# A change to a kernel

A Trainium2 kernel in Tile. Each change is traced through the code before it is run; then its result is given, and at the end why.

## The inputs

From the reference program:

~~~python
D_MODEL = 1024
BATCH = 1
SEQ = 512
DEPTH = 1
DEC_BATCH = 8
DEC_SEQ = 1
PAST_LEN = 4096
PAGE_SIZE = 128
RET_HEADS = 4
RET_DK = 128
RET_DV = 128
GDN_HEADS = 4
GDN_DK = 128
GDN_DV = 128
CONV_W = 4
D_FF = 2816
CHUNK = 64
ROPE_BASE = 10000.0
EPS = 1e-6
RET_QK = RET_HEADS * RET_DK
RET_V = RET_HEADS * RET_DV
GDN_QK = GDN_HEADS * GDN_DK
GDN_V = GDN_HEADS * GDN_DV
CONV_DIM = 2 * GDN_QK + GDN_V
SPLITS = (RET_QK, RET_QK, RET_V, RET_V, CONV_DIM, GDN_V, GDN_HEADS, GDN_HEADS, D_MODEL, D_MODEL)
D_IN = sum(SPLITS)
kernel_name = "hybrid_retention_gdn_macaron_step"
_drawn_inputs = setup_inputs
def setup_inputs(seed: int = 0) -> dict:
    key = jax.random.key(seed)
    ks = iter(jax.random.split(key, 40))
    f32 = jnp.float32
    L = DEPTH
    def nrm(shape, scale):
        return scale * jax.random.normal(next(ks), shape, f32)
    def gain(n):
        return 1.0 + nrm((L, n), 0.02)
    return {
        "x_prompt": nrm((BATCH, SEQ, D_MODEL), 1.0),
        "x_sample": nrm((DEC_BATCH, DEC_SEQ, D_MODEL), 1.0),
        "state_ret": nrm((L, DEC_BATCH, RET_HEADS, RET_DK, RET_DV), 0.1),
        "state_gdn": nrm((L, DEC_BATCH, GDN_HEADS, GDN_DK, GDN_DV), 0.1),
        "state_conv": nrm((L, DEC_BATCH, CONV_W - 1, CONV_DIM), 1.0),
        "ffn1_pre_g": gain(D_MODEL),
        "ffn1_post_g": gain(D_MODEL),
        "ffn1_w_gate": nrm((L, D_MODEL, D_FF), D_MODEL ** -0.5),
        "ffn1_w_up": nrm((L, D_MODEL, D_FF), D_MODEL ** -0.5),
        "ffn1_w_down": nrm((L, D_FF, D_MODEL), D_FF ** -0.5),
        "mix_pre_g": gain(D_MODEL),
        "mix_post_g": gain(D_MODEL),
        "w_in": nrm((L, D_MODEL, D_IN), D_MODEL ** -0.5),
        "ret_norm_g": gain(RET_V),
        "gdn_conv_w": nrm((L, CONV_W, CONV_DIM), CONV_W ** -0.5),
        "gdn_a_log": jnp.log(jax.random.uniform(next(ks), (L, GDN_HEADS), f32, 1.0, 16.0)),
        "gdn_dt_bias": nrm((L, GDN_HEADS), 0.5),
        "gdn_norm_g": gain(GDN_DV),
        "w_ret_branch": nrm((L, RET_V, D_MODEL), RET_V ** -0.5),
        "w_gdn_branch": nrm((L, GDN_V, D_MODEL), GDN_V ** -0.5),
        "w_out": nrm((L, D_MODEL, D_MODEL), D_MODEL ** -0.5),
        "ffn2_pre_g": gain(D_MODEL),
        "ffn2_post_g": gain(D_MODEL),
        "ffn2_w_gate": nrm((L, D_MODEL, D_FF), D_MODEL ** -0.5),
        "ffn2_w_up": nrm((L, D_MODEL, D_FF), D_MODEL ** -0.5),
        "ffn2_w_down": nrm((L, D_FF, D_MODEL), D_FF ** -0.5),
    }
def setup_inputs(seed=0):
    import zlib
    import numpy as np
    out = dict(_drawn_inputs(seed))
    spreads = {}
    factors = {'ffn1_post_g': 3.809,
     'mix_post_g': 10.763,
     'ret_norm_g': 19.582,
     'gdn_norm_g': 25.565,
     'ffn2_pre_g': 17.769,
     'ffn2_post_g': 34.286}
    for name, (base, spread) in spreads.items():
        noise = np.random.default_rng([zlib.crc32(name.encode()), seed]).standard_normal(out[name].shape)
        drawn = base * np.exp(spread * noise) if base else spread * noise
        out[name] = __import__('jax').numpy.asarray(drawn.astype(out[name].dtype))
    for name, factor in factors.items():
        out[name] = (out[name] * factor).astype(out[name].dtype)
    return out
~~~

## The kernel

This version passes the check below. Parts that the changes do not touch are left out, as marked.

~~~python
import numpy as np
import concourse.bass as bass
import concourse.tile as tile
from concourse import mybir
from contextlib import ExitStack
F32 = mybir.dt.float32
F32R = mybir.dt.float32r
AF = mybir.ActivationFunctionType
ALU = mybir.AluOpType
AX = mybir.AxisListType
PSUM = bass.MemoryType.PSUM
DRAM = bass.MemoryType.DRAM
P = 128
D = 1024
KD = D // P
SEQ = 512
DEC = 8
TOK = SEQ + DEC
FF = 2816
KF = FF // P
H = 4
# ... lines 22 to 26 left out
HC = TOK // 2
HALVES = ((0, HC), (HC, HC))
BRANCH_HALVES = ((0, 256), (256, TOK - 256))
PIECES, PW = 3, -(-HC // 3)
PIECE_AT = [i * (HC - PW) // (PIECES - 1) for i in range(PIECES)]
KH = KD // 2
PAD = CONV_W - 1
TURN = 48
WARM = 11
RAW_BUFS, SPLIT_BUFS, AHEAD = 2, 9, 2
SUM_LAG = 6
SLOTS = 68
RET_WAIT = 5
# ... lines 40 to 45 stand in the diff
    ("decode_gdn", 0): {1: 8, 2: 2},
    ("down_operands", 0): {9: -3},
    ("down_operands", 1): {5: -1},
    ("finish_head", 1): {3: 1},
    ("finish_head", 2): {1: 2},
# ... lines 51 to 62 left out
    ("gdn_head", 6): {0: 3},
    ("gdn_head", 7): {0: 3},
    ("leads", 0): {0: 3},
    ("post", 0): {1: 2, 2: -1},
    ("post", 1): {0: 3, 1: -3, 3: -3, 9: 2},
    ("post", 3): {0: 5, 1: -7, 2: 1},
    ("post", 4): {9: 2},
    ("pre_rms", 0): {0: 10},
    ("pre_rms", 1): {0: 3, 1: 4},
    ("pre_rms", 2): {0: -1, 1: 3},
    ("pre_rms", 3): {0: -1, 1: 3},
    ("pre_rms", 4): {0: -1, 1: 3},
    ("pre_rms", 5): {0: -1, 1: 3},
    ("pre_rms", 6): {0: -1, 1: 3},
    ("pre_rms", 7): {0: -1, 1: 3},
    ("second", 12): {3: 3},
# ... lines 79 to 88 left out
RQ, RK, RV, RG, CQ, CK, CV, GZ, GR, GG, GAB = range(11)
STATES_FROM = (RG, 3)
def proj_order():
    order = [(GAB, 0)]
    for group in ((CK, CQ, CV), (RQ, RK, RV), (RG,), (GZ,)):
        order += [(kind, h) for h in range(H) for kind in group]
    for kind in (GR, GG):
        order += [(kind, m) for m in range(KD)]
    return order
# ... lines 98 to 104 stand in the diff
            if d in (0, KD - 1):
                out += rest + [(f"dn{f}", d, 0, 8)]
            else:
                out += rest
# ... lines 109 to 118 left out
def stream(first):
    at = []
    for m in range(first, KF):
        for i, (_, _, place) in enumerate(SEVEN):
            if m == KF - 1 and i == 4:
                place = 6.5
            at.append((7 * m + place, m, i))
    return [(m, i) for _, m, i in sorted(at)]
class Both:
    def __init__(self, a, b):
        self.lists, self.n = (a, b), KF - KD
    def __len__(self):
        a, b = self.lists
# ... lines 132 to 137 stand in the diff
        nc = tc.nc
        pool = lambda name, **kw: ctx.enter_context(tc.tile_pool(name=name, **kw))
        self.cpool = pool("const", bufs=1)
        self.big = pool("big", bufs=SLOTS)
        self.raw = pool("raw", bufs=RAW_BUFS)
        self.whl = pool("whl", bufs=SPLIT_BUFS)
        self.wk = pool("wk", bufs=2)
        self.sm = pool("small", bufs=8)
        self.ps = pool("ps", bufs=8, space=PSUM)
        self.dram = pool("scratch", bufs=1, space=DRAM)
        self.n = 0
        self.unit_list = units()
        self.group, g, pairs = [], -1, {}
        for u in self.unit_list:
            if u[0] not in ("seven", "down7"):
                g += 1
                self.group.append(g)
                continue
            if u[0:3] not in pairs:
                g += 1
                pairs[u[0:3]] = g
            self.group.append(pairs[u[0:3]])
        self.group.append(g + 1)
        self.first_of = {}
# ... lines 162 to 167 stand in the diff
        self.freed = []
        self.sums_due = []
        self.hold_sums, self.pairs_upto = False, 0
        self.rooted = False
        self.ahead = 0
        self.tasks = []
        self.spawned = {}
        self.hold = False
        self.leads = 0
        self.now = 0
    def spawn(self, gen):
        key = gen.__name__
        nth = self.spawned.get(key, 0)
        self.spawned[key] = nth + 1
        later = LATER.get((key, nth), {})
        self.tasks.append([self.now + later.get(0, 0), gen, later, 0])
    def tick(self):
        self.now += 1
        self.add_sums()
        self.prefetch()
        for t in list(self.tasks):
            if t[0] <= self.now:
                try:
# ... lines 191 to 194 left out
                    t[0] = self.now + max(steps, 1)
                except StopIteration:
                    self.tasks.remove(t)
    def finish(self):
        while self.tasks:
            self.tick()
    def name(self, s):
        self.n += 1
        return f"{s}_{self.n}"
    def slot(self, name, shape=(P, TOK), dt=F32):
        return self.big.tile(list(shape), dt, tag="b", name=self.name(name))
    def work(self, tag, n):
        bufs = {"t": 2, "s": 2, "u": 3, "v": 1, "q": 2, "c": 1}.get(tag, 1)
        return self.wk.tile([P, n], F32, tag=tag, name=self.name(tag), bufs=bufs)
    def small(self, name, shape):
        return self.sm.tile(list(shape), F32, tag="s", name=self.name(name))
    def const(self, name, shape):
        return self.cpool.tile(list(shape), F32, name=self.name(name))
# ... lines 213 to 216 left out
    def load_to(self, j):
        nc, a = self.nc, self.a
        while self.raw_next < min(self.group[min(j, len(self.unit_list))] + RAW_BUFS, self.group[-1]):
            u = self.unit_list[self.first_of[self.raw_next]]
            if u[0] == "seven":
                w, m = a[f"gu{u[1]}"], u[2]
                s1, s3, a22 = self.begun.pop((u[1], m), None) or self.begin_pair(u[1], m)
                t = self.raw.tile([P, KD, P], F32, tag="raw", name=self.name("raw"))
                nc.sync.dma_start(out=t, in_=w[2 * m])
                t = [t[:, 0:KH], s3, None, a22, t[:, KH:KD], s1, None]
            elif u[0] == "down7":
                t = []
                for d in (u[2], u[2] + 1):
                    raw = self.raw.tile([P, KD, P], F32, tag="raw", name=self.name("raw"))
                    nc.sync.dma_start(out=raw, in_=a[f"dn{u[1]}"][d, :, 0:KD, :])
                    t += [raw[:, 0:KH], raw[:, KH:KD]]
# ... lines 233 to 238 left out
    def begin_pair(self, f, m, lag=SUM_LAG):
        dma, w = self.nc.sync.dma_start, self.a[f"gu{f}"]
        s1, s3, a22 = (self.slot(x, (P, KH, P)) for x in ("s1", "s3", "a22"))
        dma(out=s3, in_=w[2 * m, :, 0:KH])
        dma(out=s1, in_=w[2 * m + 1, :, 0:KH])
        dma(out=a22, in_=w[2 * m + 1, :, KH:KD])
        g = self.group[self.unit_list.index(("seven", f, m, 0))]
        self.sums_due.append((self.now + lag, g, s3, w[2 * m + 1, :, 0:KH]))
        self.sums_due.append((self.now + lag, g, s1, w[2 * m + 1, :, KH:KD]))
        return s1, s3, a22
    def add_sums(self, upto=-1):
        while self.sums_due and (self.sums_due[0][0] <= self.now and not self.hold_sums or self.sums_due[0][1] <= upto):
            _, _, out, term = self.sums_due.pop(0)
# ... lines 252 to 254 left out
    def prefetch(self, force=False, most=9):
        if self.hold and not force:
            return
        free = SPLIT_BUFS + sum(1 for t in self.freed if force or t + 2 <= self.now)
        last = self.split_next + most
        while self.split_next < min(last, len(self.unit_list)):
            j = self.split_next
            seven = self.cost(j) == 1
            if self.unit_list[j][0] == "seven" and (self.hold_sums or j >= self.pairs_upto) and not force:
                break
            ahead = 8 if seven and self.ahead else self.ahead
            ahead += j > 0 and not seven and self.unit_list[j - 1][0] == "down7"
            if self.unit_list[j][0][:2] == "dn" and self.unit_list[j][1] == KD - 1:
                ahead += 2
            if j >= self.use_next + ahead or self.slots_used + self.cost(j) > free:
                break
            if self.unit_list[j][0] == "down7":
                self.split_down7(j)
            elif seven:
                self.split_seven(j)
            else:
                nk = self.unit_list[j][3] - self.unit_list[j][2]
                self.split(j, [slice(0, nk)])
            self.load_to(self.split_next)
# ... lines 279 to 281 left out
    def split(self, j, parts):
        if j not in self.split_done:
            self.load_to(j)
            nk = self.unit_list[j][3] - self.unit_list[j][2]
            self.split_done[j] = tuple(self.whl.tile([P, nk, P], F32R, tag="w", name=self.name("w" + t)) for t in ("hi", "lo"))
            self.started(j)
        t = self.loaded[self.group[j]]
        hi, lo = self.split_done[j]
        if self.unit_list[j][0:2] == ("win", 0):
            t, hi, lo = (z[:, :, 0:GATE_COLS] for z in (t, hi, lo))
            self.split_done[j] = (hi, lo)
        for ks in parts:
            self.nc.scalar.copy(hi[:, ks], t[:, ks])
            self.nc.vector.tensor_tensor(lo[:, ks], t[:, ks], hi[:, ks].bitcast(F32), ALU.subtract)
    def split_seven(self, j):
# ... lines 297 to 303 left out
        if i == s2:
            t[s2] = self.slot("s2", (P, KH, P))
            nc.vector.scalar_tensor_tensor(out=t[s2], in0=t[5], scalar=-1.0, in1=t[0], op0=ALU.mult, op1=ALU.subtract)
        w = self.whl.tile([P, 2, KH, P], F32R, tag="w", name=self.name("w7"))
        self.split_done[j] = (w[:, 0], w[:, 1])
        self.started(j)
        nc.scalar.copy(w[:, 0], t[i])
        nc.vector.tensor_tensor(w[:, 1], t[i], w[:, 0].bitcast(F32), ALU.subtract)
        if i == 4:
            t[s4] = self.slot("s4", (P, KH, P))
            nc.vector.tensor_tensor(t[s4], t[4], t[s2], ALU.subtract)
    def split_down7(self, j):
# ... lines 316 to 322 left out
            tt(a11, a11, a22, ALU.add)
            tt(a12, a12, a11, ALU.add)
        src = (a11, a12, a22, a11, a21, a22, a12)[i]
        w = self.whl.tile([P, 2, KH, P], F32R, tag="w", name=self.name("w7"))
        self.split_done[j] = (w[:, 0], w[:, 1])
# ... lines 328 to 342 stand in the diff
        mm = self.nc.tensor.matmul
        ps = ps[0 : hi.shape[2]]
        mm(ps, hi[:, k, :], xh, start=first, stop=False, skip_group_check=more)
        mm(ps, hi[:, k, :], xl, start=False, stop=False, skip_group_check=more)
        mm(ps, lo[:, k, :], xh, start=False, stop=last, skip_group_check=more)
    def product(self, ws, xs, name, release=1, halves=HALVES):
        ps = [self.dbank(name, n) for _, n in halves]
        steps = [(w, i, k) for w, ks in ws for i, k in enumerate(ks)]
        last = len(steps) - 1
        for s, (w, i, k) in enumerate(steps):
            for hf in range(2):
                while len(xs[hf]) <= k:
# ... lines 355 to 361 stand in the diff
        count = 0
        steps = [None] * len(jobs)
        for hf in range(2):
            n = HALVES[hf][1]
# ... lines 366 to 369 left out
            for j, s in order:
                if steps[j] is None:
                    steps[j] = [(w, i, k) for w, ks in jobs[j]() for i, k in enumerate(ks)]
                w, i, k = steps[j][s]
                while len(xs[hf]) <= k:
                    self.tick()
                if ps[j] is None:
# ... lines 377 to 379 left out
                if hf and (last or steps[j][s + 1][0] is not w):
                    self.release()
# ... lines 382 to 386 left out
    def root(self, ps, n, scale, plus=None):
        m = self.small("ms", [P, n])
        if plus is None:
# ... lines 390 to 401 left out
        for c, c0 in enumerate(PIECE_AT):
# ... lines 403 to 406 left out
    def rstd(self, acc, scale, wait, plus, split=False):
        ps = self.bank("ss")
        self.sums(ps, acc, PIECES)
        _, r = self.root(ps, PIECES, scale, plus)
        if split:
            yield 1
            self.prefetch(True, 1)
            wait -= 1
        yield wait
        return self.spread(r)
    def x_tiles(self):
        return [[self.slot("x", (P, 2, HC)) for _ in range(KH)] for _ in range(2)]
    def x_of(self, k, hf):
        if self.x_whole is not None:
            return self.x_whole[k][:, hf * HC : (hf + 1) * HC]
        return self.x[hf][k // 2][:, k % 2]
    def split_x(self, k, hf, gcol):
        nc = self.nc
        c0, n = HALVES[hf]
# ... lines 426 to 428 left out
        hi, lo = t[:, 0], t[:, 1]
        nc.scalar.activation(hi, x, AF.Copy, scale=g)
        nc.vector.scalar_tensor_tensor(out=lo, in0=x, scalar=g, in1=hi.bitcast(F32), op0=ALU.mult, op1=ALU.subtract)
        return hi, lo
    def square_sum(self, acc, src, hf, first, eng):
        nc = self.nc
        n = HALVES[hf][1]
        if first:
            nc.scalar.activation(acc, src, AF.Square)
        else:
            sq = self.work("s", n)
            nc.scalar.activation(sq, src, AF.Square)
            eng.tensor_tensor(acc, acc, sq, ALU.add)
    def square(self, k, hf, eng):
        c0, n = HALVES[hf]
        x, out = self.x_of(k, hf), self.sq[k][:, c0 : c0 + n]
        if eng is self.nc.scalar:
            eng.activation(out, x, AF.Square)
        else:
            eng.tensor_tensor(out, x, x, ALU.mult)
    def pre_rms(self, xs, r, plus):
        nc = self.nc
        self.sq = sq = [self.slot("sq") for _ in range(KD)]
        for hf in range(2):
            for k in range(KD):
# ... lines 454 to 461 stand in the diff
        yield from self.inverse_rms(sq[0], r, plus)
    def inverse_rms(self, acc, r, plus, held=False):
        nc = self.nc
        ps = self.bank("ss")
        self.sums(ps, acc, 2 * PIECES)
        m, s = self.root(ps, 2 * PIECES, 1.0 / D)
        if plus is not None:
            nc.vector.tensor_scalar(plus[0:PW], m[0:PW], EPS, None, ALU.mult)
        self.rooted = True
# ... lines 471 to 475 left out
        for hf, (c0, n) in enumerate(HALVES):
# ... lines 477 to 479 left out
            else:
                nc.scalar.copy(out[:, c0 : c0 + n], pb)
                if held:
                    yield 1
        for hf, (c0, n) in enumerate(HALVES):
            r[hf] = out[:, c0 : c0 + n]
        self.hold_sums = False
    def post_last(self, pairs, acc, sq, hf, plus):
# ... lines 488 to 495 left out
        if sq is not None:
# ... lines 497 to 500 left out
            self.sums(ps, sq, PIECES)
        _, r = self.root(ps, PIECES, 1.0 / D, plus)
        banks = []
        def begin(upto):
            while len(banks) < upto:
                banks.append(self.dbank("xo", HC))
# ... lines 507 to 514 left out
        for i in range(half):
# ... lines 516 to 520 left out
            if hf and i < half // 2:
                for z in range(2):
                    k = 2 * i + z
                    mm(banks[k], self.ident, t[:, z], start=False, stop=True, skip_group_check=True)
                    nc.scalar.copy(x[:, z], banks[k])
# ... lines 526 to 531 left out
    def post(self, y, acc, hf, gnext, xs, r, plus, plus_next):
        nc = self.nc
        c0, n = HALVES[hf]
        cs = slice(c0, c0 + n)
# ... lines 536 to 538 left out
        if not hf:
            self.rooted = False
            self.leads = 0
            self.spawn(self.pre_rms(xs, r, plus_next))
        lag = 2
        for k in range(KD + lag):
            if k < KD:
                t = self.work("t", n)
                nc.vector.tensor_tensor(t, y[k][:, cs], r2, ALU.mult)
                xk = self.x_of(k, hf)
                nc.gpsimd.tensor_tensor(xk, xk, t, ALU.add)
            if k >= lag:
                xs[hf].append(self.split_x(k - lag, hf, gnext))
            if not hf and k == 1 and self.split_next < self.use_next + 2:
                self.prefetch(True, 1)
            yield 1
        if not hf:
            self.prefetch(True, 2)
    def down_pair(self, rest, F, done, load_x):
# ... lines 558 to 568 left out
        for i in range(7):
            self.product7(DOWN7, F, "dn", banks, i)
            if i == 0:
                v["p"] = self.work("u", HC)
                nc.scalar.copy(v["p"], banks[a])
            elif i == 1:
                add(0, 0, v["p"], banks[r11])
            elif i == 3:
                v["u"] = self.work("u", HC)
                nc.scalar.copy(v["u"], banks[a])
                if load_x:
                    load_x()
            elif i == 4:
                v["qs"] = self.work("q", HC)
                nc.scalar.copy(v["qs"], banks[q])
                v["qu"] = self.work("c", HC)
                tt(v["qu"], banks[q], v["u"], ALU.subtract)
                add(1, 0, v["qu"], banks[r21])
            elif i == 5:
                v["v"] = self.work("u", HC)
                nc.scalar.copy(v["v"], banks[a])
                v["qv"] = self.work("v", HC)
                tt(v["qv"], v["qs"], banks[a], ALU.subtract)
                add(1, 1, v["qv"], banks[r22])
            elif i == 6:
                add(0, 1, v["v"], banks[r12])
    def down(self, xin, pieces, gpost, gnext, held, plus=None, plus_next=None, x_from=None, seven=None):
# ... lines 596 to 598 left out
        xs, r = [[], []], [None, None]
        begun = set()
        pairs = [[], []]
        def evac(d, hf, ps):
            c0, n = HALVES[hf]
            if gnext is not None:
                while len(y) <= d:
                    y.append(self.slot("y"))
                out = y[d][:, c0 : c0 + n]
            else:
                while len(pairs[hf]) <= d // 2:
                    pairs[hf].append(self.slot("yp", (P, 2, HC)))
                out = pairs[hf][d // 2][:, d % 2]
            sq = None
            if gnext is None and hf and d == KD - 1:
                sq = self.work("s", n)
                nc.scalar.activation(sq, ps, AF.Square)
# ... lines 616 to 619 left out
            if d == KD - 1 and gnext is None:
                self.spawn(self.post_last(pairs, acc[hf], sq, hf, plus))
            elif d == KD - 1:
                self.spawn(self.post(y, acc[hf], hf, gnext, xs, r, plus, plus_next))
        def job():
            ws, k = [], 0
            for cnt in pieces:
                ws.append((self.next_unit(), range(k, k + cnt)))
                k += cnt
            return ws
# ... lines 630 to 634 left out
        for d in range(0 if seven is None else KD, KD - held):
            if d == 2 and x_from is not None:
# ... lines 637 to 652 left out
    def first_units(self, xs, name, groups):
        n = sum(len(g) for g in groups)
        ws, banks = [None] * n, [[None, None] for _ in range(n)]
        early = [self.slot("early") for _ in range(n // 2)]
        for hf, (c0, cols) in enumerate(HALVES):
            for group in groups:
                ps = {}
                for k in range(KD):
                    for j in group:
                        if ws[j] is None:
                            ws[j] = self.next_unit()
                        while len(xs[hf]) <= k:
                            self.tick()
                        if j not in ps:
                            ps[j] = self.dbank(name, cols)
                        self.passes(ws[j], k, xs[hf][k], ps[j], k == 0, k == KD - 1)
                    if len(group) > 1 or k % 2:
                        self.tick()
# ... lines 671 to 677 stand in the diff
                        self.nc.scalar.copy(banks[j][0], ps[j][rows])
                if hf:
                    self.leads += 1
        return banks
    def begin_pairs(self, f):
        for m in range(PLAIN[f], PLAIN[f] + 2):
# ... lines 684 to 690 stand in the diff
        tt, stt = nc.vector.tensor_tensor, nc.vector.scalar_tensor_tensor
        for k in range(KH):
            x11, x12, x21, x22 = (self.x_of(z, hf) for z in (k, k + KH) for hf in range(2))
            g1, g2 = (self.vec[:, gcol + z : gcol + z + 1] for z in (k, k + KH))
            ta, tb = self.slot("ta", (P, 2, HC)), self.slot("tb", (P, 2, HC))
            d = self.slot("xd", (P, 2, HC))
            nc.scalar.activation(d[:, 0], x22, AF.Copy, scale=g2)
            tt(d[:, 1], x11, x12, ALU.subtract)
            stt(out=ta[:, 1], in0=x12, scalar=g1, in1=d[:, 0], op0=ALU.mult, op1=ALU.subtract)
# ... lines 700 to 705 stand in the diff
                nc.scalar.copy(hi, t)
                tt(lo, t, hi.bitcast(F32), ALU.subtract)
                for z in range(2):
                    F[names[z]].append((hi[:, z], lo[:, z]))
            F["B11"].append(xs[0][k])
            F["B21"].append(xs[0][k + KH])
            F["B22"].append(xs[1][k + KH])
            if f == 1 and not k:
                while not self.rooted:
                    yield 0
            elif f == 1 and k == 1:
                while r[1] is None:
                    yield 0
                yield 2
            elif f == 1 and k == KH - 2:
                self.pairs_upto = 2 * PLAIN[1] - LEAD + 2
            yield 2
        self.pairs_upto = len(self.unit_list)
    def product7(self, table, F, name, banks, i):
        b, tokens = table[i][:2]
        w = self.next_unit()
        new = banks[b] is None
        if new:
            banks[b] = self.dbank(name, HC)
        for k in range(KH):
            while len(F[tokens]) <= k:
                self.tick()
            self.passes(w, k, F[tokens][k], banks[b], new and k == 0, k == KH - 1, not new)
            if k % 2:
                self.tick()
        self.release(1)
    def ffn(self, plain, xs, r, gpre, gpost, gnext, plus, plus_next, x_from):
# ... lines 738 to 741 left out
        D = {x: [] for x in ("B11", "B21", "B22", "T1", "T3", "N", "T4")}
# ... lines 743 to 749 left out
        def split_h(h):
            hh = self.slot("hh", (P, TOK), F32R)
            hl = self.slot("hl", (P, TOK), F32R)
            nc.scalar.copy(hh, h)
            yield 1
            tt(hl, h, hh.bitcast(F32), ALU.subtract)
            for hf, (c0, n) in enumerate(HALVES):
                rest[hf].append((hh[:, c0 : c0 + n], hl[:, c0 : c0 + n]))
        def hidden(m, pg, pu):
            h = self.slot("h")
            while r[0] is None or r[1] is None:
                yield 0
            ts = [self.work("t", HC) for _ in range(2)]
            for hf in range(2):
                tt(ts[hf], pg[hf], r[hf], ALU.mult)
            yield 1
            ss = [self.work("s", HC) for _ in range(2)]
            for hf in range(2):
                nc.scalar.activation(ss[hf], ts[hf], AF.Silu)
            yield 1
            for hf, (c0, n) in enumerate(HALVES):
                tt(h[:, c0 : c0 + n], pu[hf], ss[hf], ALU.mult)
            yield from made(m, h)
        def pair(m):
# ... lines 774 to 776 left out
            def at(i):
                a, b, c = banks
                if i == 0:
                    v["p1"] = self.work("u", HC)
                    nc.scalar.copy(v["p1"], a)
                elif i == 1:
                    v["q"] = self.work("q", HC)
                    nc.scalar.copy(v["q"], c)
                elif i == 2:
                    v["u"] = self.work("u", HC)
                    nc.scalar.copy(v["u"], a)
                elif i == 3:
                    v["c21"] = self.work("c", HC)
                    tt(v["c21"], c, v["u"], ALU.subtract)
                elif i == 4:
# ... lines 792 to 794 left out
                    self.spawn(first(t))
                elif i == 5:
                    v["c22"] = self.work("v", HC)
                    tt(v["c22"], v["q"], a, ALU.subtract)
                else:
                    t = self.work("t", HC)
                    tt(t, a, r[1], ALU.mult)
                    self.spawn(second(t))
# ... lines 803 to 815 left out
            return banks, at
        self.spawn(self.token_factors(xs, r, gpre, F, 1 if x_from is self.a["xT"] else 2))
        if x_from is self.a["xT"]:
            lead = self.front(xs, r)
            self.spawn(hidden(0, *lead[0:2]))
            half = [None, None]
            def up(j, hf, ps):
                half[hf] = ps
                if hf:
                    self.spawn(hidden(1, lead[2], half))
# ... lines 826 to 831 stand in the diff
                    yield from hidden(j // 2, *lead[j : j + 2])
            self.spawn(leads())
            done = 2
        for m in range(done, plain):
            pg = self.product([(self.next_unit(), range(KD))], xs, "g")
            pu = self.product([(self.next_unit(), range(KD))], xs, "u")
            if m < plain - 1:
                self.spawn(hidden(m, pg, pu))
        while r[0] is None or r[1] is None:
            self.tick()
        pairs = {}
        for n, (m, i) in enumerate(stream(plain)):
            if n == 3:
                self.spawn(hidden(plain - 1, pg, pu))
            if m not in pairs:
                pairs[m] = pair(m)
            banks, at = pairs[m]
            self.product7(SEVEN, F, "sv", banks, i)
            at(i)
        def parts(src, name):
            t = self.slot(name, (P, 2, HC), F32R)
            nc.scalar.copy(t[:, 0], src)
            tt(t[:, 1], src, t[:, 0].bitcast(F32), ALU.subtract)
            return t[:, 0], t[:, 1]
        def down_operands():
            while len(rest[1]) < SPLIT_H[1] - SPLIT_H[0] or len(late) < KF - SPLIT_H[1] + SPLIT_H[0]:
# ... lines 858 to 862 left out
            for k in range(KD):
                for hf, (c0, n) in enumerate(HALVES):
                    first8[hf].append(parts(late[k][:, c0 : c0 + n], "hp"))
                yield 2
            for k in range(KH):
                D["B11"].append(first8[0][k])
                D["B21"].append(first8[0][k + KH])
                D["B22"].append(first8[1][k + KH])
                x1, x2 = late[k], late[k + KH]
                x11, x12, x21, x22 = x1[:, 0:HC], x1[:, HC:TOK], x2[:, 0:HC], x2[:, HC:TOK]
                ta, tb = self.slot("ta", (P, 2, HC)), self.slot("tb", (P, 2, HC))
                tt(ta[:, 1], x12, x22, ALU.subtract)
                tt(tb[:, 0], ta[:, 1], x11, ALU.subtract)
                tt(tb[:, 1], x21, tb[:, 0], ALU.add)
                tt(ta[:, 0], x11, x12, ALU.subtract)
                yield 1
                for t, names in ((tb, ("N", "T4")), (ta, ("T1", "T3"))):
                    hi, lo = self.slot("th", (P, 2, HC), F32R), self.slot("tl", (P, 2, HC), F32R)
                    nc.scalar.copy(hi, t)
                    tt(lo, t, hi.bitcast(F32), ALU.subtract)
                    for z in range(2):
                        D[names[z]].append((hi[:, z], lo[:, z]))
                    yield 1
        self.spawn(down_operands())
        return self.down(first8, (8, 7, 7), gpost, gnext, 1, plus, plus_next, x_from, (rest, first8, D))
    def run(self):
# ... lines 889 to 903 left out
        for k in range(KD):
            self.lead_w.append(self.slot("leadw", (P, LEAD * P)))
            nc.sync.dma_start(out=self.lead_w[k], in_=a["lead"][:, k])
            self.x_whole.append(self.slot("x"))
# ... lines 908 to 917 left out
        xs, r = [[], []], [None, None]
        self.front_plus = plus1
        xs, r = self.ffn(PLAIN[1], xs, r, V_G1PRE, self.gh[:, 0:8], V_MPRE, plus1, None, a["xT"])
        x1, x2 = (self.dram.tile([P, 2, KD, HC], F32, name=n) for n in ("x1", "x2"))
        self.spawn(self.keep(x1, xs, r))
        xs, r = self.mixer(xs, r, plus2, x1)
        self.spawn(self.keep(x2, xs, r))
        self.ffn(PLAIN[2], xs, r, V_G2PRE, self.gh[:, 8:16], None, plus2, None, x2)
        self.finish()
    def keep(self, out, xs, r):
        x = self.x
        while len(xs[1]) < KD or r[1] is None:
            yield 0
        for hf in range(2):
# ... lines 932 to 934 left out
    def front(self, xs, r):
# ... lines 936 to 938 left out
        banks = [[self.dbank("g", HC) for _ in range(2)] for _ in range(LEAD)]
        ws = []
        def operands(k):
            x, raw = self.x_whole[k], self.lead_w[k]
            g = self.vec[:, V_G1PRE + k : V_G1PRE + k + 1]
            w = self.whl.tile([P, 2, LEAD * P], F32R, tag="w", name=self.name("wl"))
            hi, lo = self.slot("xh", (P, TOK), F32R), self.slot("xl", (P, TOK), F32R)
# ... lines 946 to 952 left out
        def squares(k):
            nonlocal acc
            sq = self.slot("sq")
# ... lines 956 to 968 left out
        def begin():
# ... lines 970 to 974 left out
            hi, lo = (self.whl.tile([P, KD, P], F32R, tag="w", name=self.name("w" + z)) for z in ("hi", "lo"))
            self.split_done[j] = (hi, lo)
            self.started(j)
            nc.scalar.copy(hi, t)
            yield 1
            tt(lo, t, hi.bitcast(F32), ALU.subtract)
            self.hold = False
        for k in range(KD):
            for j in range(LEAD):
                for hf in range(2):
                    self.passes(ws[k], j, xs[hf][k], banks[j][hf], k == 0, k == KD - 1)
                self.tick()
            self.release(1)
            if k == KD - 3:
                self.spawn(begin())
                self.prefetch(True, 1)
        return banks
    def evac_r(self, out, ps, r, off=0):
        for hf, (c0, n) in enumerate(HALVES):
            self.nc.vector.tensor_tensor(out[:, off + c0 : off + c0 + n], ps[hf], r[hf], ALU.mult)
    def mixer(self, xs, r, plus_next, x_from):
# ... lines 996 to 1000 left out
        def positions():
# ... lines 1002 to 1010 left out
            for hf, (c0, n) in enumerate(HALVES):
# ... lines 1012 to 1028 left out
        tiles, gate, lead = {}, {}, []
        def project(kind, h):
            if lead:
                ps = lead.pop(0)
            else:
                ps = self.product([(self.next_unit(), range(KD))], xs, "p")
            if (kind, h) == (CK, 1):
                self.spawn(positions())
            if kind == GAB:
                self.spawn(self.gates(self.gate_rows(ps)))
            elif kind in (CQ, CK, CV):
                tiles[kind] = self.conv(ps, kind, h)
                if kind == CV:
                    self.spawn(self.gdn_head(h, tiles[CQ], tiles[CK], tiles[CV]))
                    if h == H - 1:
                        self.spawn(self.decode_gdn())
            elif kind in (RQ, RK):
                tiles[kind] = self.rope(ps, kind, h)
            elif kind == RV:
# ... lines 1048 to 1050 left out
                self.spawn(self.ret_head(h, tiles[RQ], tiles[RK], v))
                if h == H - 1:
                    self.spawn(self.ret_rows_out())
            elif kind in (RG, GZ):
                s = sl("sg", (P, TOK))
                self.evac_r(s, ps, r)
                self.spawn(self.finish_head(kind, h, s))
                if (kind, h) == STATES_FROM:
                    self.spawn(self.decode_states())
            else:
# ... lines 1061 to 1066 left out
                self.spawn(tanh())
        lead += self.first_units(xs, "p", ((0, 1), (2, 3)))
        while r[0] is None or r[1] is None:
# ... lines 1070 to 1072 left out
        yx, part = [[], []], []
        done = set()
        def heads(out):
            while any((out, h) not in self.oparts for h in range(H)) or out not in self.dec_done:
                yield 0
            yield from self.finish_decode(out)
            done.add(out)
        self.spawn(heads(RG))
        self.spawn(heads(GZ))
        for g in (GR, GG):
# ... lines 1083 to 1088 stand in the diff
                ox = [[self.ohl[out, h, hf] for h in range(H)] for hf in range(2)]
                hi, lo = self.next_unit()
                for z in range(2):
                    ks = slice(z * H, (z + 1) * H)
                    ps = self.product([((hi[:, ks, :], lo[:, ks, :]), range(H))], ox, "br", z, BRANCH_HALVES)
                    self.spawn(self.branch(g, m + z, gate.pop((g, m + z)), ps, part, yx))
        return self.down(yx, (8,), self.vec[:, V_MPOST : V_MPOST + 8], V_G2PRE, 3, None, plus_next, x_from)
    def branch(self, g, m, gate, ps, part, yx):
        nc = self.nc
        yield 1
        if g == GR:
            part.append(self.slot("yr", (P, TOK)))
            for hf, (c0, n) in enumerate(BRANCH_HALVES):
                cs = slice(c0, c0 + n)
                nc.vector.scalar_tensor_tensor(
                    out=part[m][:, cs], in0=gate[:, cs], scalar=1.0, in1=ps[hf], op0=ALU.add, op1=ALU.mult
                )
            return
        yh = self.slot("yh", (P, TOK), F32R)
        yl = self.slot("yl", (P, TOK), F32R)
        whole = self.slot("bt")
        ts = []
        for hf, (c0, n) in enumerate(BRANCH_HALVES):
# ... lines 1112 to 1119 stand in the diff
            nc.scalar.activation(yh[:, cs], t, AF.Copy, scale=0.5)
            nc.vector.scalar_tensor_tensor(
                out=yl[:, cs], in0=t, scalar=0.5, in1=yh[:, cs].bitcast(F32), op0=ALU.mult, op1=ALU.subtract
            )
        for hf, (c0, n) in enumerate(HALVES):
            yx[hf].append((yh[:, c0 : c0 + n], yl[:, c0 : c0 + n]))
    def tr(self, out, in_):
        p = in_.shape[0]
        self.nc.tensor.transpose(out, in_, self.ident[0:p, 0:p])
    def gate_rows(self, ps):
        rows = self.slot("rows", (P, TOK))
        for hf, (c0, n) in enumerate(HALVES):
            self.nc.vector.tensor_tensor(rows[0:8, c0 : c0 + n], ps[hf][0:8], self.r[hf][0:8], ALU.mult)
        return rows
    def gates(self, rows):
# ... lines 1135 to 1160 left out
        nc.vector.tensor_tensor(t[3], t[0], t[3], ALU.subtract)
# ... lines 1162 to 1194 left out
    def decays(self, h):
# ... lines 1196 to 1204 left out
        for i in range(NCH):
            nc.vector.scalar_tensor_tensor(
# ... lines 1207 to 1210 left out
                op0=ALU.subtract,
# ... lines 1212 to 1215 left out
        nc.vector.tensor_tensor(e, pb.rearrange("p (c i) -> p c i", i=P)[:, :, P - 1], self.gcol[:, :, h], ALU.subtract)
        nc.scalar.activation(e, e, AF.Exp)
        return eg, dt
    def conv(self, ps, kind, h):
# ... lines 1220 to 1223 left out
        for hf, (c0, n) in enumerate(HALVES):
# ... lines 1225 to 1231 left out
        if h == 0 and kind != CK:
            self.spawn(self.taps(acc, cin, w, 2 if kind == CQ else 5))
# ... lines 1234 to 1252 left out
        for hf, (c0, n) in enumerate(HALVES):
# ... lines 1254 to 1518 left out
    def finish_head(self, kind, h, sg):
# ... lines 1520 to 1531 left out
        hi = self.slot("oh", (P, TOK), F32R)
        lo = self.slot("ol", (P, TOK), F32R)
# ... lines 1534 to 1539 left out
        for hf, (c0, n) in enumerate(BRANCH_HALVES):
# ... lines 1541 to 1604 left out
    def decode_states(self):
# ... lines 1606 to 1611 left out
        u = c.tile([P, H, DEC], F32, name="gu")
# ... lines 1613 to 1646 left out
        sq = self.small("gosq", [P, H, DEC])
# ... lines 1648 to 1653 left out
    def ret_norm(self):
# ... lines 1655 to 1659 left out
        sq = self.small("rsq", [P, 32])
# ... lines 1661 to 1666 left out
    def decode_gdn(self):
# ... lines 1668 to 1683 left out
        sq = self.small("gsq", [P, 64])
# ... lines 1685 to 1694 left out
    def finish_decode(self, kind):
        nc = self.nc
        on = self.on_dec_r if kind == RG else self.on_dec_g
        fs = []
        for h in range(H):
            hi, lo, g = self.oparts[kind, h]
# ... lines 1701 to 1705 left out
        for h in range(H):
            hi, lo, g = self.oparts[kind, h]
# ... lines 1708 to 1802 left out
~~~

## The check

Each version is built for the chip and then run in the instruction-level simulator with its race detector on. The run must end, and the outputs must be finite and agree with the reference within bounds. A version can fail by a data race, a semaphore race, a deadlock, NaN or inf, wrong values, a read of memory that it has not written, or a refusal by the build. The simulator fills memory that was never written with NaN and refuses most reads of bytes that still belong to an earlier tile. Tile gives a tile its slot at its first write; tiles of one tag take their slots in the order in which the code first writes them, while other ready work may be reordered; a deadlock over slots is found when the kernel is built.

## Change 1, to the kernel above

~~~diff
--- before.py
+++ after.py
@@ -40,6 +40,7 @@
 PLAIN = {1: 3, 2: 4}
 SPLIT_H = (8, 21)
 LEAD = 3
+EARLY = 8
 GATE_COLS = 72
 LATER = {
     ("begin", 0): {2: 2},
@@ -98,7 +99,7 @@
 def units():
     out = []
     for f in (1, 2):
-        out += [(f"gu{f}", j, 0, 8) for j in range(LEAD if f == 1 else 0, 2 * PLAIN[f])]
+        out += [(f"gu{f}", j, 0, 8) for j in range(LEAD if f == 1 else EARLY, 2 * PLAIN[f])]
         out += [("seven", f, m, i) for m, i in stream(PLAIN[f])]
         for d in range(KD):
             rest = [(f"dn{f}", d, 8, 15), (f"dn{f}", d, 15, 22)]
@@ -132,6 +133,11 @@
         return len(a) + (len(b) if len(a) == self.n else 0)
     def __getitem__(self, k):
         return self.lists[0][k] if k < self.n else self.lists[1][k - self.n]
+class Parts:
+    def __init__(self, tiles):
+        self.tiles, self.shape = tiles, (P, KD, P)
+    def __getitem__(self, at):
+        return self.tiles[at[1] // KH][at[0], at[1] % KH, at[2]]
 class Kernel:
     def __init__(self, ctx, tc, a):
         self.tc, self.nc, self.a = tc, tc.nc, a
@@ -162,6 +168,7 @@
         for j, g in enumerate(self.group):
             self.first_of.setdefault(g, j)
         self.loaded, self.begun = {}, {}
+        self.early, self.take_early = [], False
         self.split_done = {}
         self.raw_next = self.split_next = self.use_next = 0
         self.slots_used = 0
@@ -328,15 +335,38 @@
         self.started(j)
         self.nc.scalar.copy(w[:, 0], src)
         tt(w[:, 1], src, w[:, 0].bitcast(F32), ALU.subtract)
+    def early_units(self):
+        nc = self.nc
+        raws = []
+        for m in range(EARLY + 1):
+            if m < EARLY:
+                raws.append([self.slot("er", (P, KH, P)) for _ in range(2)])
+                for z in range(2):
+                    nc.sync.dma_start(out=raws[m][z], in_=self.a["gu2"][m, :, z * KH : (z + 1) * KH, :])
+            if m:
+                his, los = [], []
+                for t in raws[m - 1]:
+                    hi, lo = self.slot("eh", (P, KH, P), F32R), t.bitcast(F32R)
+                    nc.scalar.copy(hi, t)
+                    nc.vector.tensor_tensor(lo, t, hi.bitcast(F32), ALU.subtract)
+                    his.append(hi)
+                    los.append(lo)
+                    yield 4
+                self.early.append((Parts(his), Parts(los)))
+            yield 5
     def next_unit(self):
+        if self.take_early and self.early:
+            self.prefetch()
+            return self.early.pop(0)
         i = self.use_next
         self.use_next += 1
         self.prefetch()
         while i not in self.split_done:
             self.prefetch(True, 1)
         return self.split_done.pop(i)
-    def release(self, n=2):
-        self.freed += [self.now] * n
+    def release(self, n=2, w=None):
+        if w is None or not isinstance(w[0], Parts):
+            self.freed += [self.now] * n
     def passes(self, w, k, xhl, ps, first, last, more=False):
         hi, lo = w
         xh, xl = xhl
@@ -355,7 +385,7 @@
                     self.tick()
                 self.passes(w, i, xs[hf][k], ps[hf], s == 0, s == last)
             if s == last or steps[s + 1][0] is not w:
-                self.release(2 * release)
+                self.release(2 * release, w)
             self.tick()
         return ps
     def staged(self, jobs, size, xs, name, done, by_k):
@@ -454,8 +484,9 @@
                 while len(xs[hf]) <= k:
                     yield 0
                 self.square(k, hf, nc.scalar)
-        for k in range(1, KD):
-            nc.vector.tensor_tensor(sq[0], sq[0], sq[k], ALU.add)
+            c0, n = HALVES[hf]
+            for k in range(1, KD):
+                nc.vector.tensor_tensor(sq[0][:, c0 : c0 + n], sq[0][:, c0 : c0 + n], sq[k][:, c0 : c0 + n], ALU.add)
         while not self.leads:
             yield 0
         yield 4
@@ -671,7 +702,7 @@
                 for j in group:
                     banks[j][hf] = ps[j]
                     if hf:
-                        self.release()
+                        self.release(2, ws[j])
                     else:
                         rows = slice(0, ws[j][0].shape[2])
                         banks[j][0] = early[j // 2][rows, j % 2 * HC : j % 2 * HC + cols]
@@ -684,7 +715,7 @@
             self.begun[f, m] = self.begin_pair(f, m, 24 if f == 1 and m > PLAIN[f] else SUM_LAG)
     def token_factors(self, xs, r, gcol, F, f):
         nc = self.nc
-        while len(xs[1]) < KD or f == 2 and not self.rooted:
+        while len(xs[1]) < KD:
             yield 0
         if f == 2:
             self.begin_pairs(f)
@@ -700,6 +731,8 @@
             nc.scalar.activation(ta[:, 0], d[:, 1], AF.Copy, scale=g1)
             stt(out=tb[:, 0], in0=x11, scalar=g1, in1=ta[:, 1], op0=ALU.mult, op1=ALU.subtract)
             stt(out=tb[:, 1], in0=x21, scalar=g2, in1=tb[:, 0], op0=ALU.mult, op1=ALU.subtract)
+            while f == 2 and not self.rooted:
+                yield 0
             yield 1
             for t, names in ((ta, ("T1", "T3")), (tb, ("T2", "T4"))):
                 hi, lo = self.slot("th", (P, 2, HC), F32R), self.slot("tl", (P, 2, HC), F32R)
@@ -826,6 +859,7 @@
             self.staged([lambda: [(self.next_unit(), range(KD))]], KD, xs, "u", up, False)
             done = 2
         else:
+            self.take_early = True
             lead = self.first_units(xs, "g", ((0, 1), (2, 3)))
             def leads():
                 for j in range(0, len(lead), 2):
@@ -1083,6 +1117,8 @@
             for m in range(KD):
                 project(g, m)
         for out, g in ((RG, GR), (GZ, GG)):
+            if out == GZ:
+                self.spawn(self.early_units())
             for m in range(0, KD, 2):
                 while out not in done:
                     self.tick()
@@ -1112,8 +1148,9 @@
             cs = slice(c0, c0 + n)
             ts.append(whole[:, cs])
             nc.vector.scalar_tensor_tensor(out=ts[hf], in0=gate[:, cs], scalar=1.0, in1=ps[hf], op0=ALU.add, op1=ALU.mult)
-            nc.gpsimd.tensor_tensor(ts[hf], ts[hf], part[m][:, cs], ALU.add)
-        yield 3
+            eng = nc.vector if m == KD - 1 else nc.gpsimd
+            eng.tensor_tensor(ts[hf], ts[hf], part[m][:, cs], ALU.add)
+        yield 3 if m < KD - 1 else 2
         for hf, (c0, n) in enumerate(BRANCH_HALVES):
             cs = slice(c0, c0 + n)
             t = ts[hf]
~~~

### Trace

1. Hunks in the diff's order.
- `EARLY = 8` is new. `units()` drops `gu2` units 0..7; `range(8, 8)` is empty.
- `Parts` wraps two half tiles of shape (P, 4, P).
- `early_units` takes tag `b` slots (`er`, `eh`), loads by `nc.sync` DMA, and splits on ScalarE and VectorE.
- `next_unit` may pop `self.early`; `release` skips `Parts`; `product` and `first_units` pass the unit to it.
- `pre_rms` sums squares per half over `sq`.
- `token_factors` moves its wait for `self.rooted` from before `begin_pairs` to after the `ta`, `tb`, `d` writes.
- `ffn` sets `take_early`; the mixer spawns `early_units` at GZ.
- `branch` puts the last add on VectorE and yields 2 instead of 3 there.

2. Is the number of early units right? `first_units` with groups (0,1),(2,3) takes 4. With `done` 2 in this branch too, the loop `for m in range(done, plain)` with plain 4 takes 4 more. Eight are made and eight are used, after which `self.early` is empty and `next_unit` falls through to the `seven` units. The constants agree.

3. Could `self.early` be empty when it is asked? Spawned at tick 0, the generator yields 5 after m = 0, then 4 + 4 + 5 = 13 per trip. Unit 0 is appended at tick 13, unit 1 at 26, unit 7 at about 104. GZ products give 4 x 2 x 4 = 32 ticks and `down` gives 5 x 8 = 40 before the held units. The first pop comes well after tick 72, and `first_units` adds 16 ticks per half. Order of supply holds.

4. Indexing: `passes` asks `hi[:, k, :]`. k = 0 gives tile 0 row 0, k = 3 gives tile 0 row 3, k = 4 gives tile 1 row 0, k = 7 gives tile 1 row 3. `er[z]` was loaded from `z * KH : (z + 1) * KH`, which matches. `hi.shape[2]` is 128. The low part is written in place over `t` through an fp32r view. Reads and write are elementwise at the same address, and `scalar.copy(hi, t)` precedes it with a tracked dependency. Whether the builder accepts an fp32r operand on a tile first filled as fp32 is not shown by any printed line; the Trainium skill does not say.

5. `pre_rms` halves: for hf 0 the sum reads columns 0..259 after all eight squares of that half, for hf 1 columns 260..519. Each column gets seven additions, as before. The last branch add on VectorE has SBUF operands and is legal; its reader follows through tracked tiles.

6. Now the `b` slots. A `b` slot holds 520 fp32, 2080 bytes; `er` and `eh` need 2048 each, so shape is fine and the count matters: `SLOTS = 68`. One early unit costs two `er` and two `eh`, four slots. Eight units cost 32, and none is freed before its last matmul.

7. What does removing `gu2` from the unit list do to `load_to`? After each split, `prefetch` runs `self.load_to(self.split_next)`, whose loop goes on while `raw_next < group[j] + RAW_BUFS`. With the `gu2` units gone, the unit after the last mixer unit is `("seven", 2, 4, ...)`. When the second-last mixer unit has been split, group g (m = 4) is loaded; when the last has been split, g + 1 (m = 5) is loaded. The guard on `pairs_upto` stands at the top of the split loop and does not stop this load.

8. In `load_to`, `self.begun.pop((u[1], m), None) or self.begin_pair(u[1], m)` then finds nothing begun for (2, 4) and (2, 5), since `begin_pairs(2)` runs only in `token_factors` of the next FFN. So `begin_pair` takes s1, s3, a22 twice, six slots, in the mixer's `down`. Those are the tiles that the seven products later use.

9. `token_factors` then calls `begin_pairs(2)`, which unconditionally assigns `self.begun[f, m] = self.begin_pair(...)` for m = 4 and 5. That is a second set of six slots. No one will pop them, as groups g and g + 1 are loaded, but their DMAs are written and `sums_due` holds accumulates on them at least six ticks on. The values used stay right; the slots do not come for free.

10. How many slots are live in code order when `token_factors` has written its first `ta`, `tb`, `d`? Its entry needs `len(xs[1]) == KD`. Live then:
- x: 8 tiles (`x_tiles`, still read by the factors);
- xs: 16 pairs (one per k and half);
- early weights: 32, because hf 1 of group (0, 1) also needs `xs[1][7]` before it can finish, and groups (2, 3) and units 4..7 come later;
- `early` in `first_units`: 2;
- - first pair set: 6; second pair set: 4 (its two `a22` tiles are loaded and never read);
- - ta, tb, d: 3; sq: 8.
The sum is 79 against 68.

11. Could some be freed in time? If the pass of units 0 and 1 ended first, 8 go. But `post` appends `xs[1][7]` inside a tick, and `token_factors`, polling each tick with `yield 0`, can run in that same tick, before `first_units` resumes to issue the k = 7 passes. A hidden `LATER` entry might delay it. The old wait for `self.rooted` held `begin_pairs` back until after `self.leads` rose, thus after units 0 and 1 were finished; that wait now stands later.

12. Is waiting for a slot harmless here? The tiles of tag `b` are first written in code order. The slot wanted by `d` must come from an early unit, whose last matmul is later in code order. DMAs and PE could run on, since the PE matmuls need only xs and weights already in slots. But the orphan tiles' own accumulates, and VectorE or ScalarE work queued behind `ta` and `tb`, must also proceed. PSUM banks free through such work, so the wait can close on itself.

13. The tail of `down` is tight as well: y 8, x 8, about 16 of yx or xs[0] and sq, early up to 32, first pair set 6 gives 70. There the held matmuls free yx while `post` fills xs, and `y` frees only by later `post` work on hf 1, which needs new slots in turn. The order inside `staged` is left out, so the exact peak is open.

14. Weighing: indices, sums and supply order hold. The slot budget is exceeded by the 32 new slots together with the pairs that `load_to` now begins early and `begin_pairs` begins again. The forecast is a cycle over the `b` slots, found at build. The remaining doubt lies in the unseen `LATER` entries and `staged` order, and in the fp32r view of `er`.

Verdict before the run: it deadlocks (chance of passing: 36 in 100).

### Result

The version deadlocked.

~~~text
DeadlockException: Deadlock detected!
Tile sq_1987_11599 (needed by I-11689, InstActivation from kernel.py::476) is waiting for a slot of tag 'b' of pool 'big' (bufs=68); all of that tag's slots are held by a22_1933_11312, a22_1947_11392, eh_1826_10712, eh_1835_10758, eh_1854_10858, eh_1860_10898, eh_1876_10991, eh_1887_11039, eh_1896_11117, eh_1913_11177, eh_1924_11255, eh_1925_11282, eh_1939_11368, eh_1954_11428, eh_1963_11503, eh_1970_11544, eh_2004_11683, er_1819_10669, er_1820_10670, er_1824_10708, er_1825_10709, er_1852_10854, er_1853_10855, er_1874_10987, er_1875_10988, er_1894_11113, er_1895_11114, er_1922_11251, er_1923_1 [cut]
If the tiles on a line above must be live at the same time, raise bufs= for their tag or give some of them another tag.
  line 1824, in kernel: with tile.TileContext(nc) as tc, ExitStack() as ctx:
~~~

## Trying a fix

The waiting `sq` tile is first written by `square` in `pre_rms`, before the `ta`, `tb`, `d` of step 10. The cut list shows 15 `eh` tiles and two `a22`. Recounted: the early units likely hold 31 slots (16 `er`, 15 `eh`), and the pairs that `load_to` began hold 6. With 8 `x`, 8 `y`, 8 `xs[0]` and 7 `sq` that is 68, so the eighth `sq` finds none. Where `yh` and `yl` still live, the wait comes sooner. `EARLY = 8` set it off twice: 32 slots, and `gu2` gone from `units()`, so that `load_to` reaches `seven` in the mixer. A repair can cut both. `first_units` takes four units, so four early ones serve it. `begin_pairs` must also skip a pair already loaded, whose second six slots nobody reads.

~~~diff
--- before.py
+++ after.py
@@ -41,5 +41,5 @@
 SPLIT_H = (8, 21)
 LEAD = 3
-EARLY = 8
+EARLY = 4
 GATE_COLS = 72
 LATER = {
@@ -713,5 +713,6 @@
     def begin_pairs(self, f):
         for m in range(PLAIN[f], PLAIN[f] + 2):
-            self.begun[f, m] = self.begin_pair(f, m, 24 if f == 1 and m > PLAIN[f] else SUM_LAG)
+            if self.raw_next <= self.group[self.unit_list.index(("seven", f, m, 0))]:
+                self.begun[f, m] = self.begin_pair(f, m, 24 if f == 1 and m > PLAIN[f] else SUM_LAG)
     def token_factors(self, xs, r, gcol, F, f):
         nc = self.nc
~~~

Early weights now take 16 slots. Even with 16 `yh` and `yl`, 8 `x`, 8 `y`, 8 `xs[0]` and 8 `sq` all live, the sum is 64 of 68. `gu2` units 4 to 7 return to the list, ahead of the `seven` units, so no pair should begin in the tail. Left-out tiles may use the margin of four, the regular splits shift in time, and the fp32r view of `er` has not yet reached the simulator. These leave moderate doubt. Chance of passing: 66 in 100.

The patched version was refused by the build.

~~~text
DOES NOT COMPILE: [INTERNAL_ERROR] [NCC_INLA001] Unhandled exception with message: === BIR verification failed ===
Reason: Instruction output is consumed by FP32r matmult I-11629 but is not rounded to FP32r
Instruction: I-10671
Opcode: DMACopy
Instruction Source: (DMACopy: I-10671)Source Kernel "kernel:"File "kernel.py",line 345
Output index: 0
Argument AP:
Access Pattern: [[512,128],[1,512]]
Offset: 0
Memory Location: {er_1819_10669}@SB<0,54624>(128x2048)#Internal DebugInfo: <er_1819_10669||[128, 4, 128]>
[cut]
~~~

### A second try, on top of the first

The first fault is gone: the deadlock no longer shows, and a fault that it hid comes up, which step 4 of the trace had left open. The message names `er_1819_10669`, the first `er` half, written by DMA I-10671 as fp32 and consumed by the FP32r matmul I-11629. In `early_units`, `lo` is `t.bitcast(F32R)`, so one memory location has two writers: the `dma_start` of the raw weights and the later `tensor_tensor` that rounds. The verifier objects to the first, although the second overwrites it, because the view is an operand in `passes`. The line with `t.bitcast(F32R)` set it off. A repair can give the low half a tile of its own that only the rounding subtraction writes, as `split` and `split_down7` do. `hi` already has such a tile; no other printed operand views a loaded tile.

~~~diff
--- before.py
+++ after.py
@@ -347,5 +347,5 @@
                 his, los = [], []
                 for t in raws[m - 1]:
-                    hi, lo = self.slot("eh", (P, KH, P), F32R), t.bitcast(F32R)
+                    hi, lo = (self.slot(x, (P, KH, P), F32R) for x in ("eh", "el"))
                     nc.scalar.copy(hi, t)
                     nc.vector.tensor_tensor(lo, t, hi.bitcast(F32), ALU.subtract)
~~~

The matmuls then read only `eh` and `el`, each written once as fp32r, so the refusal should end. The `er` tiles become free after their subtraction, so four units still end at 16 slots, with a few more only while a unit is being split. That happens by about tick 57, likely before the held units fill the tail. Open risks are the slot peak in the GZ branch and faults in the simulator, which no version has reached. Chance of passing: 73 in 100.

The patched version passed the check.

The run confirms that the slot deadlock and the fp32r refusal are gone; the patched version was not run on a chip. It cures both faults and gives up half of the early units. The `begin_pairs` guard was not tested alone, so "must also skip a pair already loaded" is unproven. "which no version has reached" is false: the kernel before the change passed. "as `split` and `split_down7` do" is false for `split_down7`: it puts both halves into one F32R tile `w`, the high half written by a rounding copy and the low half by the subtraction. Of the two, only `split` gives the low half a tile of its own. That no pair begins in the tail rested on left-out lines.

## Why change 1 failed

The rule for slots comes from Tile: a tile's slot is free only after its last use, and first writes of one tag keep code order. Before the change `gu2` weights were split into the `whl` pool and took no slot of `b`, and their units kept `load_to` away from the `seven` pairs during the mixer's `down`.

The second fault has its own rule, from the build's verifier: a DMA from a kernel input that writes the memory location of an FP32r matmul operand has to round to FP32r. A later rounding write over the same bytes does not excuse a plain DMA. Before the change, in the printed splits, each weight's low half lay in an F32R tile of its own or shared with its high half, and only rounding instructions wrote that tile.

The tile `el` restores that and lets each `er` go after its split, at the same four slots per finished unit. Four units then hold 16 slots in the tail.

On a chip. The build stops while the instructions are being ordered, so no program exists and nothing reaches a chip.

The trace in hindsight. Steps 6, 7, 8 and 13 decided the first fault. The two printed `a22` tiles confirm step 8. Step 13, left open, was the nearest to the real place: the wait is for an `sq` tile of `pre_rms`, before `token_factors` writes `d`. The printed list is cut, so the shares of `x`, `y`, `xs[0]` and `sq` in the 68 slots are inferred from the code.

Step 12 is false: "The slot wanted by `d`" should be the slot wanted by `sq_1987`, before `token_factors` writes `d`. The second pair set of steps 9 and 10 had taken no slot, since `begin_pairs(2)` runs only in `token_factors`, after the code first writes the waiting `sq` tile; the 79 describes a later point never reached. Step 14 wrongly adds "`begin_pairs` begins again" to the cause. Steps 11 and 13 rested on left-out `LATER` and `staged` lines.

Step 4 left the fp32r view open. It was a second fault, which the deadlock hid until the first try. The patched version skips a pair that is already loaded; whether that case still arises cannot be read from the printed lines.

To carry over. When weights are prepared ahead in a shared slot tag and their units leave the load list, count the live slots at the tail of the previous stage, including whatever the lookahead loader now reaches and begins early. Give each fp32r matmul operand a tile that only rounding instructions write.
